# A change to a kernel

A Trainium2 kernel in raw Bass. Each change is traced through the code before it is run; then its result is given, and at the end why.

## The inputs

From the reference program:

~~~python
D_MODEL = 1024
BATCH = 1
SEQ = 256
DEPTH = 2
GRID_W = 64
CTX_LEN = 256
N_EVEN = (DEPTH + 1) // 2
N_ODD = DEPTH // 2
EPS = 1e-6
ROPE_HEAD_DIM = 64
ROPE_FREQS = ROPE_HEAD_DIM // 4
ROPE_BASE = 10000.0
SC_WIDTH = D_MODEL // 2
DA_HEADS = 4
DA_HEAD_DIM = ROPE_HEAD_DIM
DA_V_DIM = 2 * DA_HEAD_DIM
DA_QK_WIDTH = DA_HEADS * 2 * DA_HEAD_DIM
DA_WIDTH = DA_HEADS * DA_V_DIM
Q_BLOCK = 128
EVEN_SPLITS = (SC_WIDTH, 2 * SC_WIDTH, 3 * SC_WIDTH, 3 * SC_WIDTH + DA_QK_WIDTH, 3 * SC_WIDTH + 2 * DA_QK_WIDTH)
EVEN_IN = 3 * SC_WIDTH + 2 * DA_QK_WIDTH + DA_WIDTH
EVEN_OUT = SC_WIDTH + DA_WIDTH
POOL_WINDOWS = (2, 4, 8, 16)
POOL_RADII = tuple(w // 2 for w in POOL_WINDOWS)
POOL_GROUPS = 4
POOL_WIDTH = D_MODEL // 2
POOL_GROUP_DIM = POOL_WIDTH // POOL_GROUPS
RET_HEADS = 4
RET_QK_DIM = ROPE_HEAD_DIM
RET_V_DIM = 2 * RET_QK_DIM
RET_QK_WIDTH = RET_HEADS * RET_QK_DIM
RET_WIDTH = RET_HEADS * RET_V_DIM
RET_CHUNK = 128
ODD_OUT = POOL_WIDTH + RET_WIDTH
TOP_K = 4
def setup_inputs(seed=0):
    out = dict(first_inputs(seed))
    for name, value in second_inputs(seed + 1).items():
        if name != "x":
            out[name + "_2"] = value
    return out
def setup_inputs(seed=0):
    import zlib
    import numpy as np
    out = dict(_drawn_inputs(seed))
    spreads = {}
    factors = {'da_q_norm': 5.52,
     'da_k_norm': 4.811,
     'da_lq1': 7.666,
     'da_lk1': 8.0,
     'da_lq2': 6.449,
     'da_lk2': 8.0,
     'da_subln_g': 2.728,
     'pool_scale': 3.641,
     'ret_gn_g': 6.269,
     'ffn_conv_b': 8.0,
     'g_post_mix_2': 2.937,
     'attn_norm_w_2': 2.945,
     'hgrn_lb_2': 3.703,
     'hgrn_norm_w_2': 6.402,
     'g_post_ffn_2': 4.393,
     'b_router_2': 4.231,
     'b_gu_2': 8.0,
     'b_down_2': 8.0}
    for name, (base, spread) in spreads.items():
        noise = np.random.default_rng([zlib.crc32(name.encode()), seed]).standard_normal(out[name].shape)
        drawn = base * np.exp(spread * noise) if base else spread * noise
        out[name] = __import__('jax').numpy.asarray(drawn.astype(out[name].dtype))
    for name, factor in factors.items():
        out[name] = (out[name] * factor).astype(out[name].dtype)
    return out
~~~

## The kernel

This version passes the check below. Parts that the changes do not touch are left out, as marked.

~~~python
from contextlib import ExitStack
import numpy as np
import concourse.bass as bass
from concourse import mybir
ALU = mybir.AluOpType
ACT = mybir.ActivationFunctionType
AX = mybir.AxisListType
F32 = mybir.dt.float32
I32 = mybir.dt.int32
P = 128
D = 1024
DC = D // P
S = 256
T2 = 512
FFN = 2816
FC = FFN // P
# ... lines 17 to 21 left out
RING = 12
NARROW = 7
SLOT = 2048
GUC = 8
# ... lines 26 to 81 left out
def program(nc, xin, vec, tab, late, brouter, mod_w, ev_w_in, ev_w_out, od_w_in, od_w_out, pool_w,
            ffn_w_up, ffn_w_down, w_ada, w_in2, w_out2, w_router, w_gu, w_down, out):
    with ExitStack() as ctx:
        def sb(name, shape, dt=F32):
            return ctx.enter_context(nc.sbuf_tensor(name, shape, dt))
        def sem(name):
            return ctx.enter_context(nc.semaphore(name))
        wring = sb("wring", [P, RING, SLOT])
        xT = sb("xT", [P, DC, T2])
        hT = sb("hT", [P, DC, T2])
        big = sb("big", [P, 24, T2])
        tmp = sb("tmp", [P, 6, T2])
        vecs = sb("vecs", [P, NV])
        tabs = sb("tabs", [P, NT])
# ... lines 96 to 101 stand in the diff
        topi = sb("topi", [P, 8], mybir.dt.uint32)
        wr = sb("wr", [P, DC, NE])
        itab = rows.rearrange("p a b -> p (a b)")[:, 0:3 * (MAXB + 1)].bitcast(I32).rearrange("p (r b) -> p r b", r=3)
        bank = [ctx.enter_context(nc.psum_tensor(f"bank{i}", [P, 512], F32)) for i in range(8)]
        def V(name, a=0, b=None):
            at, n = VOFF[name]
            return vecs[:, at + a:at + (n if b is None else b)]
# ... lines 109 to 129 left out
        w_full = [sem(f"w_full{i}") for i in range(RING)]
        w_used = sem("w_used")
        names = {}
        def G(name):
            if name not in names:
                names[name] = sem(name)
            return names[name]
# ... lines 137 to 140 left out
        places = []
        ring_now = [range(RING)]
        ring_use = [[0, -1] for _ in range(RING)]
        handed_back = {}
        def place(pieces=1):
            i = min(ring_now[0], key=lambda i: ring_use[i][1])
            uses, last = ring_use[i]
# ... lines 148 to 150 left out
        def full(eng, key):
            b, n = turn[key]
            eng.wait_ge(bank_full[b], n + 1)
            return bank[b]
        def freed(eng, key):
            b, n = turn[key]
            eng.wait_ge(bank_free[b], n + 1)
# ... lines 158 to 160 left out
        def colsrc(w, c0, n=256, k0=0, k1=8):
            return (w[128 * k0:128 * k1, c0:c0 + n].rearrange("(k p) n -> p k n", p=P), (k1 - k0) * n)
        UNITS = [(h, qt) for h in range(4) for qt in range(4)]
        A2 = [(0, (0, 2, 4, 6)), (0, (1, 3, 5, 7)), (1, (0, 2)), (1, (1, 3)), (1, (4, 6)), (1, (5, 7))]
        NORM = [(0, 0, T2), (0, 3, T2), (1, 0, T2), (1, 3, S), (2, 0, S), (2, 3, S)]
# ... lines 166 to 237 left out
        NPAIR = FC
# ... lines 239 to 241 left out
        PART = [[wring[:, NARROW + 4, 768 * i + S * x:768 * i + S * x + S] for x in range(3)] for i in range(2)]
        COUT = [tmp[:, 4:6, :], big[:, 22:24, :]]
        DSUM = [wring[:, 4 + i, :].rearrange("p (k s) -> p k s", k=8) for i in range(3)]
        DPROD = {}
# ... lines 246 to 248 left out
        def down_banks(p):
            return [bank[(5 * p + x) % 8][:, 0:S] for x in range(5)]
        PRODUCTS = {}
        order = 0
        for i in range(NPAIR + 1):
            for name in ("first", "b22", "t2", "t1", "b21", "t3", "t4"):
                who = i - 1 if name == "b22" else i
                if 0 <= who < NPAIR:
                    order += 1
                    PRODUCTS[who, name] = order
# ... lines 259 to 270 stand in the diff
            def mm(o, l, r, start, stop, inc=None):
                ins = pe.matmul(o, l, r, start=start, stop=stop, skip_group_check=True)
                if inc is not None:
                    ins.then_inc(inc, 1)
                elif pending[0]:
                    ins.then_inc(w_used, 1)
                    pending[0] -= 1
                return ins
            def claim(key, b=None):
                if b is None:
                    b = ringbank[0] % 4
                    ringbank[0] += 1
                turn[key] = (b, turns[b])
                if turns[b]:
                    pe.wait_ge(bank_free[b], turns[b])
                turns[b] += 1
                return bank[b], bank_full[b]
            def slot(src):
                stream.append(src)
                i, uses = place(len(src) if isinstance(src, list) else 1)
                pe.wait_ge(w_full[i], 16 * (uses + 1))
                return wring[:, i, :]
            def done():
                pending[0] += 1
            def stat(key, mat, srcs, waits, b=None):
                bk, fl = claim(key, b)
                for i, s in enumerate(srcs):
                    waits(i)
                    last = i == len(srcs) - 1
                    mm(bk[:, 0:s.shape[-1]], mat, s, i == 0, last, fl if last else None)
# ... lines 301 to 307 stand in the diff
            def hwait(n, c):
                if DC * n + c + 1 > seen[0]:
                    seen[0] = DC * n + c + 1
                    pe.wait_ge(G("h_ready"), seen[0])
            def modulation(m, part):
                w = (mod_w[0], mod_w[1], w_ada[0])[m].rearrange("(p t) n -> p t n", t=8)
                bk, fl = claim(("mr", m, part), 7)
                for s in range(4):
                    ws = slot((w[:, 2 * s:2 * s + 2, D * part:D * part + D], 2048)).rearrange("p (k n) -> p k n", k=2)
                    for k in range(2):
                        t = 2 * s + k
                        for g in range(4):
# ... lines 320 to 328 stand in the diff
            def project(keys, src, n, T, wait=True, first=0, tok0=0):
                ws = slot(src).rearrange("p (k n) -> p k n", k=8)
                for cc, key in enumerate(keys):
                    bk, fl = claim(key)
                    for k in range(DC):
                        if wait:
                            hwait(n, k)
                        mm(bk[:, 0:T], ws[:, k, P * cc:P * cc + P], hT[:, k, tok0:tok0 + T],
                           k == 0, k == DC - 1, fl if k == DC - 1 else None)
                done()
            def project_rows(tag, w, c0, n, tiles, cols=range(2)):
                for s in cols:
                    ws = slot(colsrc(w, c0 + 256 * s)).rearrange("p (k n) -> p k n", k=8)
# ... lines 342 to 348 left out
            def contract(tag, w, srcs, T, waits, behind=None):
                ng = (len(srcs) + 7) // 8
                for pair in range(4):
                    b2 = [claim((tag, 2 * pair + cc)) for cc in range(2)]
                    for g in range(ng):
                        k0, k1 = 8 * g, min(8 * g + 8, len(srcs))
                        ws = slot(colsrc(w, 256 * pair, 256, k0, k1)).rearrange("p (k n) -> p k n", n=256)
                        for cc in range(2):
                            for k in range(k0, k1):
                                if pair == 0 and cc == 0:
                                    waits(k)
                                last = k == len(srcs) - 1
# ... lines 361 to 375 left out
            def ffn_seven():
# ... lines 377 to 389 left out
                def late():
                    last_product(NPAIR - 1)
                def last_product(i):
                    pe.wait_ge(G("st_c22"), i + 1)
                    product(i, "b22", pair_banks(i)[2], weights(own[i], 1, 1), hsum(3))
                    done()
                for i in range(NPAIR):
                    x0, x1, y0, y1 = pair_banks(i)
                    if i < 2:
# ... lines 399 to 404 stand in the diff
                        pe.wait_ge(G("st_out"), i - 1)
                        pe.wait_ge(G("st_c11"), i - 1)
# ... lines 407 to 421 left out
                    pe.wait_ge(G("st_u2"), i + 1)
                    if i == 0:
# ... lines 424 to 433 stand in the diff
                def group(p, g):
                    return [colsrc(w, 256 * p, 256, k0 + 4 * g, k0 + 4 * g + 4) for k0 in (0, 8)]
                def act(k0, th):
                    return [big[:, k0 + k, S * th:S * th + S] for k in range(8)]
                def run(p, name, o, mats, movs, start=False):
                    n = len(mats)
                    for k in range(n):
                        mm(o, mats[k], movs[k], start and k == 0, k == n - 1, G("dn_prod") if k == n - 1 else None)
                wsum = [WSUM[k // 4][:, :, k % 4, :] for k in range(8)]
                for p in range(4):
                    x0, x1, y0, y1, z = down_banks(p)
                    DPROD["slots", p] = len(stream)
                    wg = [slot(group(p, g)).rearrange("p (h k n) -> p h k n", h=2, k=4) for g in range(2)]
                    wd = slot(colsrc(w, 256 * p, 256, 16, 22)).rearrange("p (k n) -> p k n", n=256)
                    def raw(h, nh):
                        return [wg[k // 4][:, h, k % 4, P * nh:P * nh + P] for k in range(8)]
                    def sums(t):
                        return [wsum[k][:, t, :] for k in range(8)]
                    def direct(nh):
                        return [wd[:, k, P * nh:P * nh + P] for k in range(6)]
                    def kept(x):
                        return [DSUM[x][:, k, :] for k in range(8)]
                    if p == 0:
                        pe.wait_ge(G("st_out"), NPAIR - 1)
                        pe.wait_ge(G("st_c11"), NPAIR - 1)
# ... lines 459 to 470 stand in the diff
                    if p == 0:
                        pe.wait_ge(G("st_out"), NPAIR)
                        pe.wait_ge(G("st_c11"), NPAIR)
                    else:
# ... lines 475 to 492 stand in the diff
                pe.wait_ge(G("dn_c11"), 4)
# ... lines 494 to 496 left out
            modulation(0, 0)
            turn_rows(0, 0)
            modulation(0, 1)
            turn_rows(0, 1)
            bk, fl = claim("lam")
# ... lines 502 to 549 left out
            def fill(u, held):
                ws = held.rearrange("p (k n) -> p k n", k=8)
# ... lines 552 to 556 left out
                else:
                    part, j = FILL[u]
                    bk, fl = claim(("g", part, j))
                    for k in range(DC):
                        mm(bk[:, :], ws[:, k, P * (j % 2):P * (j % 2) + P], hT[:, k, :], k == 0, k == DC - 1,
                           fl if k == DC - 1 else None)
            for u in range(len(UNITS) + 2):
                if u < len(UNITS):
                    scores(u)
                    if u == 0:
                        held = slot(colsrc(win, 2560 + 256))
                    elif u >= 4 and u % 2 == 0:
                        part, j = FILL[u]
                        held = slot(colsrc(win, 512 * part + P * j))
# ... lines 571 to 597 stand in the diff
                freed(pe, key)
                bk, fl = claim(("rrot", i))
                mm(bk[:, 0:S], rotm, RK[i][:, 0:S] if i < 2 else RQ[i - 2], True, True, fl)
            def ret_scores(u):
# ... lines 602 to 604 left out
                bk, fl = claim(("ra", u), 4 + u % 2)
# ... lines 606 to 634 left out
            ws = slot((pool_w[0].rearrange("g c d -> c g d"), 512))
# ... lines 636 to 673 left out
            def a_pv(pair):
# ... lines 675 to 678 left out
                for i in range(len(hs)):
                    for kt in range(qt + 1):
                        for u, (bk, fl) in zip(pair, bks):
# ... lines 682 to 684 left out
                            last = i == len(hs) - 1 and kt == qt
# ... lines 686 to 807 left out
            def wslot(s, e):
                i, uses, last = places[base + s]
# ... lines 810 to 820 left out
            def gather(sels, inc):
                pe.wait_ge(G("m_sel"), sels)
                for tt in range(2):
                    for i in range(2):
                        last = tt == 1 and i == 1
# ... lines 826 to 835 left out
            def gate_up(ts, e, first=None):
                for t in ts:
                    ws = wslot(t, e)
# ... lines 839 to 847 left out
            def down(e):
                for s in range(4):
                    ws = wslot(GUC + s, e).rearrange("p (j n) -> p j n", j=2)
                    for j in range(2):
                        k = 2 * s + j
                        for i in range(2):
                            last = j == 1 and i == 1
# ... lines 855 to 916 left out
        def _(act):
            chain = [0]
            def link(ins):
                chain[0] += 1
                ins.then_inc(G("act_chain"), 1)
                act.wait_ge(G("act_chain"), chain[0])
            def A(o, i, f, **kw):
                return act.activation(o, i, f, **kw)
# ... lines 925 to 932 left out
            def norm_root(n, ready):
                m, part, T = NORM[n]
                if n in (0, 2, 4):
                    logs()
                for c in range(DC):
                    ready(c)
                    A(hT[:, c, 0:T], xT[:, c, 0:T], ACT.Square).then_inc(G("x_squared"), 1)
                rstd(("stat", n), tmp[:, 0, 0:T], D, T).then_inc(G("rstd"), 1)
            def norm_affine(n):
                m, part, T = NORM[n]
# ... lines 943 to 965 left out
            def ffn_seven():
                for i in range(NPAIR + 1):
                    if i < NPAIR:
                        act.wait_ge(G("st_prod"), PRODUCTS[i, "first"])
                        if i >= 2:
                            act.wait_ge(G("st_c22"), i - 1)
                        A(PART[i % 2][0], pair_banks(i)[0], ACT.Copy).then_inc(G("st_p1"), 1)
                    jj = (i - 1) // 2
                    if i % 2:
                        act.wait_ge(G("st_out"), i)
                        act.wait_ge(G("st_c11"), i)
                        for c in range(2):
                            j = 2 * jj + c
                            if j >= 4:
                                act.wait_ge(G("st_act"), j - 3)
                            A(tmp[:, j % 4, :], COUT[0][:, c, :], ACT.Identity, scale=V1("fcw_0", FC + j),
                              bias=V1("fcb_0", j)).then_inc(G("ffn_mid"), 1)
                    if i < NPAIR:
                        act.wait_ge(G("st_prod"), PRODUCTS[i, "b21"])
                        if i >= 2:
                            if i % 2:
                                act.wait_ge(G("st_act"), 2 * jj)
                            else:
                                act.wait_ge(G("st_conv"), i // 2)
                        A(COUT[i % 2][:, 0, 0:S], pair_banks(i)[0], ACT.Copy).then_inc(G("st_c11"), 1)
# ... lines 991 to 993 left out
                            A(tmp[:, j % 4, :], tmp[:, j % 4, :], ACT.Silu).then_inc(G("ffn_silu"), 1)
# ... lines 995 to 1010 stand in the diff
            act.wait_ge(G("vecs_in"), 16)
            act.wait_ge(G("cs_zero"), 1)
            A(cs[:, :, 0:2], V("cin").rearrange("p (t w) -> p t w", w=2), ACT.Silu)
            A(cs[:, :, 2], V("c2"), ACT.Silu).then_inc(G("cond"), 1)
# ... lines 1015 to 1017 left out
            take_rows(0, 0)
            take_rows(0, 1)
# ... lines 1020 to 1061 left out
            def copy_o(u):
                h, qt = UNITS[u]
                bk = full(act, ("o", u))
                release(A(Oh(h)[:, P * qt:P * qt + P], bk[:, 0:P], ACT.Copy), ("o", u))
            def copy_c(j):
                bk = full(act, ("g", 1, j))
                release(A(big[:, 20 + j, :], bk[:, :], ACT.Copy), ("g", 1, j))
            for u in range(len(UNITS) + 2):
                if u < len(UNITS):
                    exps(u)
                if u < 4:
# ... lines 1073 to 1080 stand in the diff
                    copy_o(u - 2)
            freed(act, ("o", len(UNITS) - 1))
            full(act, ("g", 0, 3))
            for h in range(4):
                A(hT[:, h, :], Oh(h), ACT.Square).then_inc(G("o_squared"), 1)
# ... lines 1086 to 1090 left out
            norm(2, lambda c: act.wait_ge(G("dn_res"), c + 1))
            act.dma_start(xT[:, 2:DC, S:T2], late.rearrange("p (k s) -> p k s", s=S)).then_inc(G("late_loaded"), 16)
            link(A(sm[:, 24:32], vecs[:, VOFF["decf"][0]:VOFF["decf"][0] + 8], ACT.Exp))
            link(A(sm[:, 24:32], sm[:, 24:32], ACT.Copy, scale=-1.0))
            def decay(h):
                if h:
                    act.wait_ge(G("rd_done"), h)
                else:
# ... lines 1099 to 1104 stand in the diff
                release(A(RK[i], bk[:, :], ACT.Copy), ("rk", i))
            decay(1)
            for i in range(2):
                bk = full(act, ("rq", i))
                release(A(RQ[i], bk[:, 0:S], ACT.Copy, scale=0.125), ("rq", i))
            decay(2)
            for s in range(2):
                for tt in range(4):
                    bk = full(act, ("v1", s, tt))
                    release(A(RV[tt][:, 256 * s:256 * s + 256], bk[:, 0:256], ACT.Copy), ("v1", s, tt))
# ... lines 1115 to 1234 left out
            rstd("post", tmp[:, 0, 0:S], D, S).then_inc(G("post_rstd"), 1)
# ... lines 1236 to 1255 left out
            def take_rows_x(n):
                act.wait_ge(G("m_rows"), n)
                A(XS, bank[7][:, :], ACT.Copy).then_inc(G("m_rows_out"), 1)
# ... lines 1259 to 1261 left out
            def take_act(n):
                act.wait_ge(G("m_at"), n)
                A(AC, bank[6][:, :], ACT.Copy).then_inc(G("m_ac"), 1)
            def take_g(n):
                act.wait_ge(G("m_gt"), n)
                A(SGT, bank[7][:, 0:S], ACT.Copy).then_inc(G("m_sgt"), 1)
# ... lines 1268 to 1281 left out
            for c in range(DC):
                A(hT[:, c, 0:S], bank[c // 2][:, S * (c % 2):S * (c % 2) + S], ACT.Square).then_inc(G("fin_sq"), 1)
# ... lines 1284 to 1287 left out
        def _(dve):
            chain = [0]
            v = dve
            def link(ins):
                chain[0] += 1
                ins.then_inc(G("dve_chain"), 1)
                dve.wait_ge(G("dve_chain"), chain[0])
            def TT(o, a, b, op):
                return v.tensor_tensor(o, a, b, op)
            def TS(o, a, s1, s2, op0, op1=None):
                return v.tensor_scalar(o, a, s1, s2, op0, op1) if op1 is not None else v.tensor_scalar(o, a, s1, None, op0)
            def STT(o, a, s1, b, op0, op1):
                return v.scalar_tensor_tensor(o, a, s1, b, op0, op1)
            MUL, ADD, SUB = ALU.mult, ALU.add, ALU.subtract
            def modulation(m, part):
                w = 2 if m < 2 else 1
                key = ("mod", m, part)
                bk = full(dve, key)
                mv = modv[:, m, 8 * part:8 * part + 8, :].rearrange("p (g i) w -> p g i w", i=2)
                bs = V(f"mod_b{m}", 8 * part, 8 * part + 8).rearrange("p (g i) -> p g i", i=2)
                tr = bk[:, 0:256].rearrange("p (i g w) -> p g i w", i=2, g=4)
                for x in range(w):
                    ins = TT(mv[:, :, :, x], tr[:, :, :, 2 if m == 2 else x], bs, ADD)
                release(ins, key)
                if part % 3 == 1:
                    freed(dve, key)
                    gain = (("n1_0", "n2_0"), ("n1_1", "n2_1"), ("gpm", "gpf"))[m][part // 3]
                    STT(gsc[:, 2 * m + part // 3, :, 0:w], modv[:, m, 8 * part:8 * part + 8, 0:w], 1.0,
                        V(gain).unsqueeze(2).to_broadcast([P, DC, w]), ADD, MUL).then_inc(G("gsc"), 1)
            def norm(n):
                T = NORM[n][2]
                dve.wait_ge(G("rstd"), n + 1)
                for c in range(DC):
                    TT(hT[:, c, 0:T], xT[:, c, 0:T], tmp[:, 0, 0:T], MUL).then_inc(G("x_scaled"), 1)
# ... lines 1322 to 1330 left out
            def ffn(l, T):
                for j in range(FC):
                    t = seg(tmp[:, j % 4, :], T)
                    bk = seg(full(dve, ("fa", l, j)), T)
                    dve.wait_ge(G("ffn_mid"), FC * l + j + 1)
# ... lines 1336 to 1338 left out
                    if j % 2:
                        for i in (j - 1, j):
                            bk = full(dve, ("fb", l, i))
                            dve.wait_ge(G("ffn_silu"), FC * l + i + 1)
# ... lines 1343 to 1346 left out
            def ffn_seven():
                def down_weight_sums(p, g):
                    at, uses, last = places[DPROD["slots", p] + g]
                    ws = wring[:, at, :].rearrange("p (h k n) -> p h k n", h=2, k=4)
                    b11, b12, b21, b22 = ws[:, 0, :, 0:P], ws[:, 0, :, P:], ws[:, 1, :, 0:P], ws[:, 1, :, P:]
# ... lines 1352 to 1355 left out
                    else:
                        dve.wait_ge(G("st_prod"), PRODUCTS[NPAIR - 2 + g, "t4"])
                    link(TT(t1, b12, b11, SUB))
                    link(TT(t2, b22, t1, SUB))
                    TT(t3, b22, b12, SUB)
# ... lines 1361 to 1366 stand in the diff
                    dve.wait_ge(G("st_act"), 2 * jj + 2)
                    link(TT(s1, a21, a22, ADD))
                    link(TT(s2, s1, a11, SUB))
                    TT(a21, a11, a21, SUB)
                    TT(s4, a12, s2, SUB).then_inc(G("dn_hsum"), 1)
# ... lines 1372 to 1399 stand in the diff
                def weight_sums(i):
                    at, uses, last = places[PAIR_SLOT[i]]
                    ws = wring[:, at, :].rearrange("p (k n) -> p k n", k=8)
                    b11, b12, b21, b22 = ws[:, 0:4, 0:P], ws[:, 0:4, P:], ws[:, 4:8, 0:P], ws[:, 4:8, P:]
                    t1, t2, t3, t4 = (WSUM[i % 2][:, t] for t in range(4))
                    dve.wait_ge(w_full[at], 16 * (uses + 1))
                    if i >= 2:
                        dve.wait_ge(G("st_prod"), PRODUCTS[i - 2, "t4"])
# ... lines 1408 to 1411 left out
                def hidden_sums():
# ... lines 1413 to 1417 left out
                    TT(HSUM[2], hT[:, 0:4, 0:S], hT[:, 0:4, S:T2], SUB).then_inc(G("st_hsum"), 1)
                    dve.wait_ge(G("st_hsum"), 1)
                    TT(HSUM[3], hT[:, 4:8, 0:S], HSUM[1], SUB).then_inc(G("st_hsum"), 1)
                def u2(i):
                    p1, q2, q3 = PART[i % 2]
                    dve.wait_ge(G("st_p1"), i + 1)
                    dve.wait_ge(G("st_prod"), PRODUCTS[i, "t2"])
                    TT(q2, pair_banks(i)[1], p1, ADD).then_inc(G("st_u2"), 1)
                def lower(i):
                    x0, x1, y0, y1 = pair_banks(i)
                    p1, q2, q3 = PART[i % 2]
                    dve.wait_ge(G("st_prod"), PRODUCTS[i, "t3"])
                    link(TT(q3, x1, p1, ADD))
                    TT(COUT[i % 2][:, 1, S:T2], y0, q3, ADD).then_inc(G("st_c22"), 1)
                    dve.wait_ge(G("st_prod"), PRODUCTS[i, "t4"])
                    TT(COUT[i % 2][:, 0, S:T2], q3, y1, SUB)
                def upper(i):
                    dve.wait_ge(G("st_prod"), PRODUCTS[i, "b22"])
                    TT(COUT[i % 2][:, 1, 0:S], pair_banks(i)[2], PART[i % 2][1], ADD).then_inc(G("st_out"), 1)
                def convolve(jj):
                    for c in range(2):
                        j = 2 * jj + c
                        t, co = seg(tmp[:, j % 4, :], T2), seg(COUT[0][:, c, :], T2)
# ... lines 1441 to 1444 left out
                def gate(jj):
                    dve.wait_ge(G("st_out"), 2 * jj + 2)
                    dve.wait_ge(G("st_c11"), 2 * jj + 2)
                    for c in range(2):
                        j = 2 * jj + c
                        dve.wait_ge(G("ffn_silu"), j + 1)
                        TT(big[:, j, :], tmp[:, j % 4, :], COUT[1][:, c, :], MUL).then_inc(G("st_act"), 1)
                dve.wait_ge(w_used, PAIR_SLOT["free"])
# ... lines 1453 to 1470 left out
                upper(NPAIR - 1)
# ... lines 1472 to 1479 stand in the diff
            TT(sm[:, 32:36], V("hlb", 0, 4), V("hlb", 4, 8), SUB).then_inc(G("lb_diff"), 1)
            dve.wait_ge(G("tabs_in"), 16)
            norm(0)
            modulation(0, 0)
            modulation(0, 1)
# ... lines 1485 to 1512 left out
            def att_p(u):
# ... lines 1514 to 1521 left out
                STT(e0, e0, sm[:, o + 4:o + 5], e1, MUL, SUB).then_inc(G("att_p"), 1)
            def conv_gates(part, j):
                cx, y = big[:, 20 + j, :], Yc(j)
                if part == 2:
# ... lines 1526 to 1532 left out
                    link(STT(yy[:, :, 0:S - 1], cc[:, :, 1:S], V1("scw", 8 + j), yy[:, :, 0:S - 1], MUL, ADD))
                elif part == 0:
# ... lines 1535 to 1537 left out
            for u in range(len(UNITS) + 1):
                if u < len(UNITS):
                    att_max(u)
                if u >= 1:
# ... lines 1542 to 1549 stand in the diff
                TS(Oh(h), Oh(h), 1.0 - LAM0, None, MUL).then_inc(G("o_normed"), 1)
            residual("wo0", 0, 2, T2)
            norm(1)
            ffn_seven()
            norm(2)
            dve.wait_ge(G("x_scaled"), 3 * DC)
            for kt in range(2):
                s_ = slice(S * kt, S * kt + S)
                TS(DISTF[:, s_], C("rbase"), -128.0 * kt, 0.0, ADD, ALU.max)
                TS(MASKF[:, s_], C("rbase"), -128.0 * kt, 0.0, ADD, ALU.is_ge)
                TS(MASKB[:, s_], C("rbase"), -128.0 * kt, 0.0, ADD, ALU.is_le)
                link(TS(DISTB[:, s_], C("rbase"), -1.0, 128.0 * kt, MUL, ADD))
                TS(DISTB[:, s_], DISTB[:, s_], 0.0, None, ALU.max)
                c_ = slice(T2 + S * kt, T2 + S * kt + S)
                TS(DISTF[:, c_], C("rbase"), 256.0 - 128.0 * kt, None, ADD)
# ... lines 1565 to 1570 stand in the diff
                link(TT(EXPB[:, 0:T2], EXPB[:, 0:T2], MASKB, MUL))
                TT(RD[h], RD[h], EXPB, ADD).then_inc(G("rd_done"), 1)
# ... lines 1573 to 1788 left out
            def activate(n):
# ... lines 1790 to 1795 left out
                STT(LI, LI, 1.0, GL, ADD, MUL).then_inc(G("m_prod"), 1)
# ... lines 1797 to 1833 left out
        def _(sp):
            sp.dma_start(xT[:, :, :], xin).then_inc(G("x_loaded"), 16)
            n0 = MOE["slot0"]
            def load(n, src, w, at=0):
                i = places[n][0]
                sp.dma_start(wring[:, i, at:at + w] if len(src.shape) == 2 else
                             wring[:, i, at:at + w].rearrange("p (k n) -> p k n", k=src.shape[1]),
                             src).then_inc(w_full[i], 16)
            def wait_free(n):
                i, uses, last = places[n]
                if last >= 0:
                    sp.wait_ge(w_used, last + 1)
                if (last + 1, i) in handed_back:
                    if handed_back[last + 1, i]:
                        sp.wait_ge(G("st_prod"), PRODUCTS[NPAIR - 1, "b22"])
# ... lines 1849 to 1854 stand in the diff
                    for x, (piece, w) in enumerate(src):
# ... lines 1856 to 1861 stand in the diff
                return w_down[0, e, 256 * (s - GUC):256 * (s - GUC) + 256, :].rearrange("(j p) n -> p j n", p=P)
            for s in range(RING):
                wait_free(n0 + s)
                load(n0 + s, expert(s, 0), SLOT)
            sp.wait_ge(G("tables"), 1)
            with sp.Fori(1, NE) as e:
                c = sp.value_load(itab[0:1, 1, bass.ds(e - 1, 1)], min_val=0, max_val=MAXB - 2)
                for s in range(RING):
                    sp.wait_ge(G("moe_used"), c * RING + (s + 1))
# ... lines 1871 to 1874 left out
            for c in range(DC):
                sp.wait_ge(G("x_final"), c + 1)
                sp.dma_start(out[P * c:P * c + P, :], xT[:, c, 0:S]).then_inc(G("stored"), 16)
            sp.wait_ge(G("stored"), 16 * DC)
def columns(a):
    return np.asarray(a).reshape(-1, P).T
def kernel(**inputs):
# ... lines 1882 to 1914 left out
    args = [nc.dram_tensor("in_" + n, a.shape, mybir.dt.from_np(a.dtype), kind="ExternalInput").ap()
            for n, a in arrays.items()]
    args.append(nc.dram_tensor("out_x", (D, S), F32, kind="ExternalOutput").ap())
# ... lines 1918 to 1920 left out
~~~

## The check

Each version is built for the chip and then run in the instruction-level simulator with its race detector on. The run must end, and the outputs must be finite and agree with the reference within bounds. A version can fail by a data race, a semaphore race, a deadlock, NaN or inf, wrong values, a read of memory that it has not written, or a refusal by the build. The simulator fills memory that was never written with NaN and refuses most reads of bytes that still belong to an earlier tile. The race detector takes semaphore waits and drains, with what follows from them, as order. Queue order serves between TensorE's matmuls and transposes, except in the row-tile case below; on another engine it does not order a compute instruction's write after an earlier compute instruction's read, whatever the distance. It also counts as data races, when nothing orders them, two engines on one PSUM bank and 32-partition quadrant, reads included; two matmuls from different row tiles of one tiling mode into one bank and quadrant; and two Pool instructions in which different Q7 cores both read or both write the same 16 partitions, the cores being counted from each operand's start partition. A wait on an engine's compute instruction covers its earlier compute instructions. Most reads of SBUF or PSUM bytes last written under another tensor's name are refused, padding included.

## Change 1, to the kernel above

~~~diff
--- before.py
+++ after.py
@@ -96,6 +96,7 @@
         modv = sb("modv", [P, 3, 48, 2])
         gsc = sb("gsc", [P, 6, DC, 2])
         cs = sb("cs", [P, DC, 32])
+        sel = sb("sel", [P, 64])
         sm = sb("sm", [P, 128])
         brow = sb("brow", [1, NE])
         rows = sb("rows", [P, 2, 256])
@@ -259,12 +260,18 @@
         def pair_banks(i):
             return [bank[4 * (i % 2) + x][:, 0:S] for x in range(4)]
         PAIR_SLOT = {}
+        MODW = [wring[:, NARROW, 0:D], wring[:, NARROW, D:], hT[:, 6:8, :].rearrange("p a s -> p (a s)")]
+        sum0, sum1, sum2 = (t.rearrange("p a s -> p (a s)") for t in (tmp[:, 0:2, :], tmp[:, 2:4, :], big[:, 22:24, :]))
+        sum3 = wring[:, NARROW + 4, D:]
+        ACC = [(sum0, sum1), (sum2, sum3), (sum0,), (sum1,), (sum2,)]
+        summed = [0]
+        for part in range(5):
+            for t in range(8):
+                summed.append(summed[-1] + len(ACC[part]))
         MOE = {}
-        MOD_U = (3, 5, 9, 13, 15)
         FILL = {4 + 6 * pr + 2 * i + j: (part, 2 * pr + j) for pr in range(2) for i, part in enumerate((1, 2, 0))
                 for j in range(2)}
         IN_NORM = {1: (1, 5), 2: (2, 0), 3: (2, 3), 4: (2, 4)}
-        MOD_ORDER = [(m, part) for m in range(3) for part in range(6)]
         @block.tensor
         def _(pe):
             pending = [0]
@@ -301,7 +308,7 @@
             def norm(n):
                 T = NORM[n][2]
                 stat(("stat", n), ones, [hT[:, c, 0:T] for c in range(DC)],
-                     lambda c: pe.wait_ge(G("x_squared"), DC * n + c + 1), 4 if n == 2 else None)
+                     lambda c: pe.wait_ge(G("x_squared"), DC * n + c + 1), 5 if n == 2 else None)
                 if n in IN_NORM:
                     modulation(*IN_NORM[n])
             seen = [0]
@@ -320,9 +327,20 @@
                             mm(bk[32 * g:32 * g + 32, 0:256], cs[:, t, :], ws[:, k, 256 * g:256 * g + 256],
                                t == 0, t == 7, fl if t == 7 and g == 3 else None)
                     done()
-            def turn_rows(m, part):
+            def reduce(m, part, b):
+                ws = ACC[part]
+                if part == 0:
+                    pe.wait_ge(G("sel_set"), 1)
+                pe.wait_ge(G("mod_acc"), summed[8 * part + 8])
+                bk, fl = claim(("mr", m, part), b)
+                for x, acc in enumerate(ws):
+                    last = x == len(ws) - 1
+                    for g in range(4):
+                        mm(bk[32 * g:32 * g + 32, 0:256], sel[:, 32 - x:64 - x], acc[:, 256 * g:256 * g + 256],
+                           x == 0, last, fl if last and g == 3 else None)
+            def turn_rows(m, part, b=None):
                 freed(pe, ("mr", m, part))
-                bk, fl = claim(("mod", m, part), 6 if m == 0 else 7)
+                bk, fl = claim(("mod", m, part), b if b is not None else 6 if m == 0 else 7)
                 for i in range(2):
                     ins = pe.transpose(bk[:, P * i:P * i + P], rows[:, part % 2, P * i:P * i + P], ident)
                 ins.then_inc(fl, 1)
@@ -399,6 +417,9 @@
                         for b in range(4 * i, 4 * i + 4):
                             if turns[b]:
                                 pe.wait_ge(bank_free[b], turns[b])
+                    if i == 2:
+                        ring_now[0] = range(4)
+                        PAIR_SLOT["free_down"] = max(ring_use[x][1] for x in range(4, NARROW)) + 1
                     PAIR_SLOT[i] = len(stream)
                     own[i] = slot(colsrc(ffn_w_up[0], FFN * (i % 2) + 256 * (i // 2))).rearrange("p (k n) -> p k n", k=8)
                     if i >= 2:
@@ -424,10 +445,10 @@
                         pe.wait_ge(G("st_hsum"), 3)
                     product(i, "t3", x1, sums(i, 2), hsum(2))
                     product(i, "t4", y1, sums(i, 3), moving(1, 1), True)
-                ring_now[0] = (0, 1, 2, 3, NARROW, NARROW + 1)
-                for i in (NARROW, NARROW + 1):
-                    handed_back[len(places), i] = True
-                    ring_use[i][1] = len(places) - 1
+                ring_now[0] = (0, 1, 2, 3, NARROW + 1)
+                handed_back[len(places), NARROW + 1] = True
+                ring_use[NARROW + 1][1] = len(places) - 1
+                PAIR_SLOT["down"] = len(places)
                 down_seven(late)
             def down_seven(late):
                 w = ffn_w_down[0]
@@ -459,12 +480,18 @@
                         pe.wait_ge(G("st_act"), 16)
                     if p >= 2:
                         pe.wait_ge(G("dn_res"), 2 * (p - 1))
+                    if p == 3:
+                        freed(pe, ("mod", 1, 0))
                     run(p, "first", x0, raw(0, 0), act(0, 0), True)
                     if p == 0:
                         late()
                         pe.wait_ge(G("dn_hsum"), 4)
                     pe.wait_ge(G("dn_wsum"), 2 * p + 2)
                     run(p, "t2", x1, sums(1), kept(1), True)
+                    if p == 2:
+                        freed(pe, ("mod", 1, 5))
+                    if p == 3:
+                        freed(pe, ("mr", 1, 0))
                     run(p, "t1", y0, sums(0), kept(0), True)
                     pe.wait_ge(G("dn_u2"), p + 1)
                     run(p, "t3", x1, sums(2), act(0, 1))
@@ -475,18 +502,31 @@
                         pe.wait_ge(G("dn_c11"), p)
                     run(p, "t4", y1, sums(3), act(8, 1), True)
                     run(p, "b21", x0, raw(1, 0), act(8, 0))
+                    if p:
+                        pe.wait_ge(G("dn_res"), 2 * p)
+                    if p == 1:
+                        turn_rows(1, 5, 4)
+                    if p == 2:
+                        reduce(1, 0, 1)
+                    if p == 3:
+                        reduce(1, 1, 4)
+                        reduce(1, 2, 6)
                     if p == 0:
                         pe.wait_ge(G("st_act"), FC)
                     run(p, "d11", x0, direct(0), [big[:, 16 + k, 0:S] for k in range(6)])
                     pe.wait_ge(G("dn_c22"), p + 1)
                     run(p, "b22", y0, raw(1, 1), kept(2))
                     run(p, "d12", y0, direct(1), [big[:, 16 + k, 0:S] for k in range(6)])
+                    if p == 2:
+                        turn_rows(1, 0, 7)
+                    if p == 3:
+                        turn_rows(1, 1, 5)
                     run(p, "d21", y1, direct(0), [big[:, 16 + k, S:T2] for k in range(6)])
                     run(p, "d22", z, direct(1), [big[:, 16 + k, S:T2] for k in range(6)], True)
                     for i in range(3):
                         done()
                 ring_now[0] = range(RING)
-                for i in (4, 5, 6, NARROW + 2, NARROW + 3, NARROW + 4):
+                for i in (4, 5, 6, NARROW, NARROW + 2, NARROW + 3, NARROW + 4):
                     handed_back[len(places), i] = False
                     ring_use[i][1] = len(places) - 1
                 pe.wait_ge(G("dn_res"), 6)
@@ -571,27 +611,27 @@
                     fill(u, held)
                     if u == 3 or (u >= 4 and u % 2):
                         done()
-                if u in MOD_U:
-                    modulation(1, MOD_U.index(u))
-                if u - 1 in MOD_U:
-                    turn_rows(1, MOD_U.index(u - 1))
                 if 1 <= u <= len(UNITS):
                     turn_p(u - 1)
                 if u >= 2:
                     pv(u - 2)
             for h in range(4):
                 stat(("os", h), ones, [hT[:, h, :]], lambda i: pe.wait_ge(G("o_squared"), h + 1))
-            ring_now[0] = range(4)
-            PAIR_SLOT["free"] = max(ring_use[i][1] for i in range(4, RING)) + 1
+            ring_now[0] = range(NARROW)
+            PAIR_SLOT["free"] = max(ring_use[i][1] for i in range(NARROW, RING)) + 1
             contract("wo0", ev_w_out[0], [Yc(j) for j in range(4)] + [Oh(h) for h in range(4)], T2,
                      lambda k: freed(pe, ("g", 0, k)) if k < 4 else pe.wait_ge(G("o_normed"), k - 3))
             ffn_seven()
-            turn_rows(*IN_NORM[1])
+            turn_rows(1, 2, 4)
             norm(2)
+            reduce(1, 3, 6)
+            reduce(1, 4, 4)
             win = od_w_in[0]
             project([("rk", 0), ("rk", 1)], colsrc(win, 768), 2, T2)
             turn_rows(*IN_NORM[2])
+            turn_rows(1, 3, 6)
             project([("rq", 0), ("rq", 1)], colsrc(win, 512), 2, S)
+            turn_rows(1, 4, 7)
             project_rows("v1", win, 1024, 2, range(4))
             for i in range(4):
                 key = ("rk", i) if i < 2 else ("rq", i - 2)
@@ -995,16 +1035,18 @@
             def down_seven():
                 for p in range(4):
                     act.wait_ge(G("dn_prod"), DPROD[p, "first"])
-                    if p == 1:
-                        act.wait_ge(G("st_out"), NPAIR)
+                    if p:
+                        act.wait_ge(G("dn_c22"), p)
+                    A(PART[0][0], down_banks(p)[0], ACT.Copy).then_inc(G("dn_p1"), 1)
                     if p >= 2:
-                        act.wait_ge(G("dn_c22"), p - 1)
-                    A(PART[p % 2][0], down_banks(p)[0], ACT.Copy).then_inc(G("dn_p1"), 1)
+                        take_rows(1, p - 2)
+                take_rows(1, 2)
+            in_rows = {}
             def take_rows(m, part):
                 bk = full(act, ("mr", m, part))
-                i = MOD_ORDER.index((m, part))
-                if i >= 2:
-                    full(act, ("mod", *MOD_ORDER[i - 2]))
+                if part % 2 in in_rows:
+                    full(act, in_rows[part % 2])
+                in_rows[part % 2] = ("mod", m, part)
                 release(A(rows[:, part % 2, :], bk[:, 0:256], ACT.Copy), ("mr", m, part))
             act.dma_start(vecs[:, :], vec).then_inc(G("vecs_in"), 16)
             act.dma_start(tabs[:, :], tab).then_inc(G("tabs_in"), 16)
@@ -1073,8 +1115,6 @@
                     take_v(1, u)
                 if u in FILL and FILL[u][0] == 1:
                     copy_c(FILL[u][1])
-                if u in MOD_U:
-                    take_rows(1, MOD_U.index(u))
                 if 1 <= u <= len(UNITS):
                     copy_pt(u - 1)
                 if u >= 2:
@@ -1099,6 +1139,8 @@
                     act.wait_ge(G("dist"), 1)
                 A(RD[h], DISTF, ACT.Exp, scale=sm[:, 24 + h:25 + h])
                 A(EXPB, DISTB, ACT.Exp, scale=sm[:, 28 + h:29 + h]).then_inc(G("decays"), 1)
+            take_rows(1, 3)
+            take_rows(1, 4)
             decay(0)
             for i in range(2):
                 bk = full(act, ("rk", i))
@@ -1361,6 +1403,8 @@
                     TT(t4, b21, t2, SUB).then_inc(G("dn_wsum"), 1)
                 def down_hidden_sums(jj):
                     k = 2 * jj - 8
+                    if k == 0:
+                        dve.wait_ge(w_used, PAIR_SLOT["free_down"])
                     a11, a21 = big[:, k:k + 2, 0:S], big[:, k:k + 2, S:T2]
                     a12, a22 = big[:, k + 8:k + 10, 0:S], big[:, k + 8:k + 10, S:T2]
                     s1, s2, s4 = (DSUM[x][:, k:k + 2, :] for x in range(3))
@@ -1372,28 +1416,53 @@
                 def add_to_x(c, hf, src):
                     return STT(xT[:, c, S * hf:S * hf + S], src, modv[:, 0, 40 + c, hf:hf + 1],
                                xT[:, c, S * hf:S * hf + S], MUL, ADD)
+                steps = iter([(part, t, x) for part in range(5) for t in range(8) for x in range(len(ACC[part]))])
+                def accumulate(count):
+                    for i in range(count):
+                        part, t, x = next(steps)
+                        n, acc = 8 * part + t, ACC[part][x]
+                        if x == 0:
+                            dve.wait_ge(G(f"modw_in{n % 3}"), 16 * (n // 3 + 1))
+                        if t == 0 and x == 0 and part >= 2:
+                            full(dve, ("mr", 1, 0 if part < 4 else 1))
+                        if t:
+                            dve.wait_ge(G("mod_acc"), summed[n - 1] + x + 1)
+                            ins = STT(acc, MODW[n % 3], cs[:, t, x:x + 1], acc, MUL, ADD)
+                        else:
+                            ins = TS(acc, MODW[n % 3], cs[:, t, x:x + 1], None, MUL)
+                        ins.then_inc(G("mod_acc"), 1)
                 def down_results(p):
                     x0, x1, y0, y1, z = down_banks(p)
-                    p1, q2, q3 = PART[p % 2]
-                    co = COUT[p % 2]
+                    p1, q2, q3 = PART[0]
+                    co = COUT[0]
                     c21, c12, c22 = co[:, 0, S:T2], co[:, 1, 0:S], co[:, 1, S:T2]
+                    if p == 0:
+                        dve.wait_ge(G("st_act"), FC)
+                    accumulate(4 if p else 2)
                     dve.wait_ge(G("dn_p1"), p + 1)
                     dve.wait_ge(G("dn_prod"), DPROD[p, "t2"])
                     TT(q2, x1, p1, ADD).then_inc(G("dn_u2"), 1)
+                    accumulate(4)
                     dve.wait_ge(G("dn_prod"), DPROD[p, "t3"])
                     link(TT(q3, x1, p1, ADD))
                     TT(c22, y0, q3, ADD).then_inc(G("dn_c22"), 1)
+                    accumulate(2 if p < 3 else 4)
                     if p < 3:
                         down_weight_sums(p + 1, 0)
                         down_weight_sums(p + 1, 1)
                     dve.wait_ge(G("dn_prod"), DPROD[p, "d11"])
                     add_to_x(2 * p, 0, x0).then_inc(G("dn_c11"), 1)
+                    accumulate(4)
                     dve.wait_ge(G("dn_prod"), DPROD[p, "d12"])
                     link(TT(c12, y0, q2, ADD))
                     add_to_x(2 * p + 1, 0, c12)
+                    if p == 1:
+                        modulation(1, 5)
                     dve.wait_ge(G("dn_prod"), DPROD[p, "d21"])
                     link(TT(c21, y1, q3, ADD))
                     add_to_x(2 * p, 1, c21).then_inc(G("dn_res"), 1)
+                    if p >= 2:
+                        modulation(1, p - 2)
                     dve.wait_ge(G("dn_prod"), DPROD[p, "d22"])
                     link(TT(c22, z, c22, ADD))
                     add_to_x(2 * p + 1, 1, c22).then_inc(G("dn_res"), 1)
@@ -1472,8 +1541,10 @@
                 gate(NPAIR // 2 - 1)
                 for p in range(4):
                     down_results(p)
-                modulation(*IN_NORM[1])
+                modulation(1, 2)
             v.memset(cs[:, :, :], 0.0).then_inc(G("cs_zero"), 1)
+            link(v.memset(sel[:, :], 0.0))
+            v.memset(sel[:, 32:33], 1.0).then_inc(G("sel_set"), 1)
             dve.wait_ge(G("vecs_in"), 16)
             TT(sm[0:64, 0:1], V("lq1")[0:64], V("lk1")[0:64], MUL)
             TT(sm[0:64, 1:2], V("lq2")[0:64], V("lk2")[0:64], MUL).then_inc(G("lam_prod"), 1)
@@ -1542,8 +1613,6 @@
                     att_p(u - 1)
                 if u - 1 in FILL:
                     conv_gates(*FILL[u - 1])
-                if u - 1 in MOD_U:
-                    modulation(1, MOD_U.index(u - 1))
             for h in range(4):
                 dve.wait_ge(G("o_rstd"), h + 1)
                 link(STT(Oh(h), Oh(h), V("subln"), tmp[:, h, :], MUL, MUL))
@@ -1565,6 +1634,8 @@
                 ins = TS(DISTB[:, c_], C("rbase"), -1.0, 256.0 + 128.0 * kt, MUL, ADD)
             ins.then_inc(G("dist"), 1)
             modulation(*IN_NORM[2])
+            modulation(1, 3)
+            modulation(1, 4)
             for h in range(4):
                 dve.wait_ge(G("decays"), h + 1)
                 TT(RD[h][:, 0:T2], RD[h][:, 0:T2], MASKF, MUL)
@@ -1849,6 +1920,16 @@
                     else:
                         sp.wait_ge(G("dn_prod"), DPROD[3, "d22"])
                         sp.wait_ge(G("dn_res"), DC)
+                        full(sp, ("mr", 1, 4))
+            def load_mod(n):
+                part, t = n // 8, n % 8
+                if n == 0:
+                    sp.wait_ge(G("st_prod"), PRODUCTS[NPAIR - 1, "b22"])
+                if n >= 3:
+                    sp.wait_ge(G("mod_acc"), summed[n - 2])
+                w = mod_w[1].rearrange("(p t) n -> p t n", t=8)
+                sp.dma_start(MODW[n % 3], w[:, t, D * part:D * part + D]).then_inc(G(f"modw_in{n % 3}"), 16)
+            beside = {4: range(0, 7), 7: range(7, 15), 10: range(15, 28), 13: range(28, 40)}
             for n, src in enumerate(stream):
                 wait_free(n)
                 if isinstance(src, list):
@@ -1856,6 +1937,8 @@
                         load(n, piece, w, w * x)
                 else:
                     load(n, *src)
+                for k in beside.get(n - PAIR_SLOT["down"], ()):
+                    load_mod(k)
             def expert(s, e):
                 if s < GUC:
                     return w_gu[0, e, P * s:P * s + P, :]
~~~

### Trace

1. The hunks in order.
 - New SBUF tensor `sel` [128,64].
 - `MODW` (three 1024-word buffers: slot 7 low half, slot 7 high half, `hT[:,6:8]`), sums `sum0..sum3`, `ACC`, `summed`; `MOD_U` and `MOD_ORDER` removed.
 - `norm(2)` statistic moves to bank 5.
 - `reduce`, and `turn_rows` with a bank argument.
 - At i == 2 the ring narrows to 0..3 and `free_down` is recorded.
 - Down ring becomes (0,1,2,3,8).
 - `down_seven` on PE gains reduces, turns and waits.
 - The ring before `wo0` widens to 0..6.
 - ACT `down_seven` and `take_rows` change; takes 3 and 4 come before `decay`.
 - DVE: `free_down` wait, `accumulate`, `PART[0]`/`COUT[0]` always, modulations.
 - `sel` memsets; SP `load_mod` and `beside`.

2. Counts. `len(ACC[part])` is 2,2,1,1,1, so `summed[8]`=16, `summed[16]`=32, `[24]`=40, `[32]`=48, `[40]`=56. `accumulate` per p: p=0 gives 2+4+2+4=12; p=1 and p=2 give 4+4+2+4=14 each; p=3 gives 4+4+4+4=16. The total is 56, so the iterator is exactly consumed. Loads: 7+8+13+12=40, also exact. Each p streams three slots, so `beside` keys 4,7,10,13 need down+13 to exist: `down` to `down`+11 are the down slots, and +12, +13 are the first slots after (rk, rq projections).

3. Does load timing deadlock? Loads 28..39 sit after stream item down+13, the second odd projection. Item down+12 is the `rk` slot and +13 is the `rq` slot. By name order: `ffn_seven()`, `turn_rows(1,2,4)`, `norm(2)`, `reduce(1,3,6)`, `reduce(1,4,4)`, then `project(rk)`. But `norm(2)` calls `modulation(*IN_NORM[2])`, which is (2,0) and takes four slots. So down+12..+15 are the four `w_ada` slots, and +13 is the second of them. Loading is prefetch: these do not need PE to have reached them, only their slot free.

4. DVE's accumulation in p=3 consumes steps 40..55, which is parts 3 and 4 (`summed[24]`=40). Those are n=24..39. Loads 15..27 follow down+10, 28..39 follow down+13. So DVE in p=3 at step 44 needs load 28, hence SP must pass `wait_free(down+12)` and `wait_free(down+13)` while `down_results(3)` is unfinished. After the down loop `ring_now[0] = range(RING)` and slots 4,5,6,7,9,10,11 get `handed_back[len(places), i] = False` with `ring_use[i][1] = len(places)-1`. `place` takes the min last use. Handed-back slots take last = len(places)-1, while slots 0..3 and 8 were used by the down items, with last values set in lines left out.

5. What does `last` count? `wait_free` waits `w_used >= last+1`, and `w_used` counts `done()`, one per slot. `places` entries are indexed by stream number, so the last use of a slot is its stream index. Slots 0,1,2,3,8 hold the last five of the down items: +7..+11. All of these are at most len(places)-1 = down+11; the smallest is down+7. So `place` for down+12 takes the slot of down+7, down+13 that of down+8, down+14 that of down+9, +15 that of +10. Ties at down+11 with handed-back slots come later. Items +12 and +13 thus wait `w_used >= down+8` and `down+9`, and `handed_back` keys hold (len(places), i) for other slots only, so neither waits `dn_res >= DC`.

6. When is `w_used >= down+9` reached? Items +6,+7,+8 belong to p=2, whose three `done()` calls raise `pending` after p=2's `d22`. The increments go with the next `mm` calls lacking `inc`: in p=3's "first" run, 7 of its 8 matmuls have no inc, so three increments land there. p=3 "first" needs `freed(pe, ("mod",1,0))`, i.e. DVE `modulation(1,0)` in p=2, before p=3's accumulations. So down+9 is reached without p=3's DVE steps. Loads 28..39 then proceed with `mod_acc` alone.

7. Down+10 and +13 for earlier loads: load 7..14 come after item +7, load 15..27 after +10. Item +7 uses ring of five: +5 reuses the slot of +0, +7 that of +2, waiting `w_used >= down+3`: p=0's done, landing in p=1's "first". Item +10 reuses +5: `w_used >= down+6`, p=2's "first". Item +4 takes the fifth slot, presumably 8, which waits b22 of pair 21. DVE needs: p=0 steps 0..11 are n=0..5, loads 0..6 after +4. p=1 steps 12..25 cover n=6..12, loads after +7: satisfied by p=1 "first". p=2 steps 26..39: n=13,14,15 then part 2, n=16..23 (steps 32..39). Loads 15.. need p=2's "first", which waits `dn_res >= 2`. Fine. But before +10 SP must issue loads 7..14, the last needing `mod_acc >= summed[12]`=24, i.e. p=1. Fine.
 Item +7 follows loads 0..6; load 6 needs `summed[4]`=8, inside p=0. Items +5 and +6 precede p=1's second and third slots: +5 waits `w_used >= down+1`, p=1 "first", whose own slots are +3,+4. Here wg of p=1 is +3,+4 and wd +5. PE claims the wait for `wd` before "first" runs: `wd = slot(...)` waits `w_full` at the top of p. So PE waits for +5 before any p=1 matmul.

8. Does that close a cycle? Slot for +5 needs `w_used >= down+1` if it reuses +0's slot. With ring (0,1,2,3,8), what lasts do the slots hold? At i==2 the ring became 0..3; slot 8 is given last = len(places)-1 = down-1, and slots 0..3 hold down-4..down-1. So +0..+3 take four, +4 the fifth, +5 the slot of +0. The three `done()` of p=0 raise `pending` to 3 after `d22`. Which later `mm` without `inc` comes before p=1's `wd` wait? In p=0, none after `done()`. But `late()` and `product` also call `done`, and those are consumed earlier.
 For p=1 PE first calls `slot` three times, then matmuls. The `w_full` wait for +5 needs SP to load +5, which needs `w_used >= down+1`, which needs an `mm` behind that wait.

9. Is `pending` really released only there? `mm` increments `w_used` only in an `elif pending[0]`, on the call after `done()`. The old ring of six gave +6 = first reuse of +0: p=1 would wait +3,+4,+5 with no reuse, and p=2's +6,+7,+8 need down+1..+3, released in p=1. With five slots the reuse falls one item earlier. Unless p=0's `done()` count is not the first thing: `w_used` totals every `done`, one per stream slot, since `wait_free` equates `last+1` with slots finished. In this text `modulation`, `project`, `contract` (partly left out) and the pairs each give one per slot, so `w_used` before p=1 is at most down + 0. 

10. Could `places` index be offset by slots not released, or `last` be the pre-use value of another kind? `slot(src)` calls `place(pieces)`; lines 148–150 that append to `places` are left out. `wait_free` reads `last` and waits `last+1`; `handed_back[len(places), i]` is keyed with `(last + 1, i)` where last = len(places)-1, so `last` is an index in `places`, which confirms the reading. `down_weight_sums(p, g)` uses `places[DPROD["slots", p] + g]` equally.
 But `late()` at p=0: pair 21's `done()` comes in `last_product`, after `first` of p=0, so one pending sits earlier and is spent by p=0's matmuls. It stays within `down` total. Slots 0..3's `wait_free` for +3 waits `w_used >= down` (pair 21), after `late`. Item +3 belongs to p=1, so that is fine.

11. The one doubtful point is whether p=0's dones flush before p=1. The matmuls of `run(p, "d22")` precede the three `done()` lines. The left-out lines hold no known flush between, as the hunk prints straight from `done()` to the loop's end and the loop head is printed too. p=1's `slot(group(p, g))` and `slot(colsrc(w, 256 * p, 256, 16, 22))` come before any `run`. So PE stands at `w_full` of slot of +5 for a load that SP holds for `w_used >= down+1`.

12. Recheck the claim that +4 fits slot 8 and +5 none other: ring has five members, items +0..+5 are six, so at least one reuse among them is certain by pigeonhole. The reused slot belongs to one of p=0's items or p=1's +3/+4, released at best after p=0's `done()` and a later plain `mm`. No ordering of `min` avoids it. SP's own `wait_free(+5)` therefore never passes, unless piece counts matter: `place(2)` for a list changes only the count of DMAs.

13. Remaining places, briefly. `sel[:, 32 - x:64 - x]` with its one at column 32 selects row x; all written before `sel_set`. `sum3` shares slot 11 with `PART` (words 0..1535 against 1024..2047): `PART[1]` is at 768..1535, so `sum3` overlaps it; `st_act` >= 22 implies the pairs' results are out. Bank 5 for `norm(2)` is p-dependent but claimed through `bank_free`. None is met before p=1.

14. Weighing: the narrowed down ring of five slots against six slots needed before any release is certain on every schedule. The forecast is that PE and SP block on each other at the start of p=1, and the run hangs.

Verdict before the run: it deadlocks (chance of passing: 14 in 100).

### Result

The version deadlocked.

~~~text
DeadlockException: Deadlock detected!
simulate(): machine quiescent with 40 timeline(s) still parked — deadlock:
  Core 0: PE waits for SP, SP waits for PE.
  The program has branches, so an instruction said to be still to come may never run.
  Core 0: PE is stuck at I-1902 (Matmult, kernel.py:279): w_full3 (Sem119) is 176 and must be >= 192. SP I-8441 (DMACopy, kernel.py:1910) would add 16, but SP is 
~~~

## Trying a fix

Step 12 found this: `w_full3` at 176, needing 192, is SP's withheld twelfth load of slot 3, likely item down+5. The cut message shows PE and SP waiting on each other. Acquiring `wd` after "first" lets that run release earlier slots; this also covers p=2 and p=3.

~~~diff
--- before.py
+++ after.py
@@ -466,5 +466,4 @@
                     DPROD["slots", p] = len(stream)
                     wg = [slot(group(p, g)).rearrange("p (h k n) -> p h k n", h=2, k=4) for g in range(2)]
-                    wd = slot(colsrc(w, 256 * p, 256, 16, 22)).rearrange("p (k n) -> p k n", n=256)
                     def raw(h, nh):
                         return [wg[k // 4][:, h, k % 4, P * nh:P * nh + P] for k in range(8)]
@@ -514,4 +513,5 @@
                     if p == 0:
                         pe.wait_ge(G("st_act"), FC)
+                    wd = slot(colsrc(w, 256 * p, 256, 16, 22)).rearrange("p (k n) -> p k n", n=256)
                     run(p, "d11", x0, direct(0), [big[:, 16 + k, 0:S] for k in range(6)])
                     pe.wait_ge(G("dn_c22"), p + 1)
~~~

"first" now waits only for the two `wg` slots, whose predecessors are already released. Its seven plain matmuls supply the three pending `w_used` increments, so SP can load `wd`. Stream order and `DPROD["slots", p]` stay unchanged, and `direct` reads `wd` only from "d11" on. The `load_mod` thresholds trace without a cycle. The main risk is a race or a bank conflict in the moved modulation work, hidden until now by the hang. Chance of passing: 77 in 100.

The patched version failed with a data race.

~~~text
RaceCondition: Single-core race (core 0)
WRITE(big) without proper synchronization with prior op READ(big) which is PE instruction #1700, but this WRITE is only synchronized with PE instructions through #1661.
Prior Instruction I-2277 :  PE Matmult out=[dt.float32@bank4_set+32768:[[512, 32], [1, 256]]] in=[dt.float32@big_set+11776:[[12288, 128], [1, 256]], dt.float32@sel_set+32:[[64, 128], [1, 32]]] start_tensor_calc=True stop_tensor_calc=True tile_size=(128, 32) tile_position=(0, 64) 
Current Instruction I-7255 : DVE TensorScalarPtr out=[dt.float32@big_set+11776:[[12288, 128], [1, 256]]] in=[dt.float32@tabs_set+1408:[[2194, 128], [1, 256]], -0, 0] op0=AluOpType.add reverse0=False op1=AluOpType.is_ge reverse1=False apply_transpose=False is_tensor_scalar_addr=False is_scalar_tensor_tensor=False is_tensor_tensor_scan=False negate_second_output=False 
~~~

### A second try, on top of the first

The deadlock is gone, and a race that it hid now shows. The PE matmul reads `big` at +11776, which is 23*512: the start of `big[:, 23, :]`, word 512 of `sum2` and so g == 2 of `reduce(1, 4, 4)`. DVE's `is_ge` TS into `MASKF` writes the same 256 words. DVE's known PE order ends at #1661, the read is #1700. Change 1 made that area the accumulator of part 4 and put its reduce after `norm(2)`, yet DVE still builds the masks after only `x_scaled`. A repair must put the reduce before the first DVE write. Waiting on `("mr", 1, 4)` there also covers `reduce(1, 3, 6)`, earlier in PE order, which reads `sum1`. ACT's decays wait `dist`, so they inherit the order.

~~~diff
--- before.py
+++ after.py
@@ -1623,4 +1623,5 @@
             norm(2)
             dve.wait_ge(G("x_scaled"), 3 * DC)
+            full(dve, ("mr", 1, 4))
             for kt in range(2):
                 s_ = slice(S * kt, S * kt + S)
~~~

The wait covers every matmul up to `reduce(1, 4, 4)` before any distance or mask is written. It should close no cycle: both reduces need sums already finished in `down_results(3)`, bank 6 freed by ACT, and bank 4 freed by `modulation(1, 2)`, which DVE finishes earlier. Later increments of bank 4 follow the counted one. The remaining risk is another reuse of `tmp`, `big` or slot 7 in left-out lines. Chance of passing: 78 in 100.

The patched version passed the check.

The run confirms that no further deadlock or race follows; nothing was run on a chip. The patch cures both faults. Moving `wd` keeps five slots and stream order. The new wait gives up the overlap of DVE's distances and masks with the reduces of parts 3 and 4. Only the `MASKF` write was reported. So the second try's "must" is too strict: the reduce has to come before the first write to the bytes that it reads, and a sum placed in other, free bytes would also do.

## Why change 1 failed

A slot can be loaded again only after its release is issued, and by the printed `mm` that release rides on a later matmul without `inc`. With the old six slots the first reuse was +6, in p=2, behind p=1's matmuls. With five, +5 reuses the slot of +0, whose release rides on p=1's "first", and PE waited for +5 before that run. The Trainium skill (Debugging Trainium Hangs) names unsatisfiable semaphore waits as a cause of hangs, so a chip would hang too.

The second rule: a write on one engine needs a wait that covers another engine's earlier read of the same bytes. Before the change no reduce read `big[:, 22:24, :]`.

The trace in hindsight. The forecast was right. Steps 8 and 11 decided it, with step 12's count.

Step 2's "(rk, rq projections)" and step 3's "the second odd projection" and "Item down+12 is the `rk` slot and +13 is the `rq` slot" are false: items +12 to +15 are the four of `modulation(2, 0)`, as step 3 then finds. Step 6's "down+9 is reached without p=3's DVE steps" is false: p=3's "first" stands behind the wait for +11, which SP loads after `load_mod(27)`, and that waits `mod_acc` >= `summed[25]` = 41, the first DVE step of p=3. That step needs nothing from p=3's matmuls. Step 7's "Items +5 and +6 precede p=1's second and third slots" is false: +5 is p=1's third, +6 p=2's first. Step 8 says that `product` calls `done`; the printed call stands in `last_product`, once per pair. Step 13's "Bank 5 for `norm(2)` is p-dependent" is false: `5 if n == 2 else None` is fixed.

Step 10 rests partly on left-out lines about `places`; the result supports its reading. Step 13 looked at `sum3` but not at who next writes the areas of `sum1` and `sum2`, and so missed the race that the second run showed.

To carry over. When a ring of weight slots shrinks, count the slots claimed up to each wait on a load, and check that the release of the slot to be reused is issued before that wait, since here a release rides on a later matmul. When a buffer gains a later reader, check the next writer's waits too.
